# A change to a kernel

A Trainium2 kernel in raw Bass. Each change is traced through the code before it is run; then its result is given, and at the end why.

## The inputs

From the reference program:

~~~python
D_MODEL = 1024
BATCH = 1
SEQ = 512
DEPTH = 2
DEC_BATCH = 8
DEC_SEQ = 8
PAST_LEN = 4096
PAGE_SIZE = 128
D_PLE = 256
D_FF = 2816
D_HALF = D_MODEL // 2
H_A = 4
DK_A = D_HALF // H_A
DV_A = D_HALF // H_A
H_B = 4
DK_B = D_HALF // 2 // H_B
DV_B = D_HALF // H_B
GLA_RANK = 16
GLA_GATE_NORM = 16.0
H_C = 4
DK_C = D_MODEL // H_C
DV_C = 2 * D_MODEL // H_C
ROPE_THETA = 10000.0
CHUNK = 64
EPS = 1e-6
N_AB_LAYERS = (DEPTH + 1) // 2
N_RET_LAYERS = DEPTH // 2
AB_SIZES = (H_A * DK_A, H_A * DK_A, H_A * DV_A, H_A * DV_A,
            H_B * DK_B, H_B * DK_B, H_B * DV_B, GLA_RANK, H_B * DV_B)
RET_SIZES = (H_C * DK_C, H_C * DK_C, H_C * DV_C, H_C * DV_C)
kernel_name = "hgrn2_gla_retnet_macaron_step"
F32 = jnp.float32
_drawn_inputs = setup_inputs
def setup_inputs(seed: int = 0) -> dict:
    key = jax.random.key(seed)
    ks = iter(jax.random.split(key, 40))
    def nrm(shape, scale):
        return jax.random.normal(next(ks), shape, F32) * scale
    def gain(shape):
        return 1.0 + nrm(shape, 0.02)
    d_ab_in = sum(AB_SIZES)
    d_ret_in = sum(RET_SIZES)
    return {
        "x_prompt": nrm((BATCH, SEQ, D_MODEL), 1.0),
        "x_sample": nrm((DEC_BATCH, DEC_SEQ, D_MODEL), 1.0),
        "state_hgrn": nrm((N_AB_LAYERS, DEC_BATCH, H_A, DK_A, DV_A), 0.5),
        "state_gla": nrm((N_AB_LAYERS, DEC_BATCH, H_B, DK_B, DV_B), 0.5),
        "state_ret": nrm((N_RET_LAYERS, DEC_BATCH, H_C, DK_C, DV_C), 0.5),
        "p_prompt": nrm((DEPTH, BATCH, SEQ, D_PLE), 1.0),
        "p_sample": nrm((DEPTH, DEC_BATCH, DEC_SEQ, D_PLE), 1.0),
        "norm_ffn1": gain((DEPTH, D_MODEL)),
        "ffn1_w_in": nrm((DEPTH, D_MODEL, 2 * D_FF), D_MODEL ** -0.5),
        "ffn1_w_out": nrm((DEPTH, D_FF, D_MODEL), D_FF ** -0.5),
        "norm_mix": gain((DEPTH, D_MODEL)),
        "ab_w_in": nrm((N_AB_LAYERS, D_MODEL, d_ab_in), D_MODEL ** -0.5),
        "ab_w_gk2": nrm((N_AB_LAYERS, GLA_RANK, H_B * DK_B), GLA_RANK ** -0.5),
        "ab_b_gk": nrm((N_AB_LAYERS, H_B * DK_B), 0.1),
        "hgrn_lb_logits": nrm((N_AB_LAYERS + 1, H_A * DK_A), 0.5),
        "ab_gn_hgrn": gain((N_AB_LAYERS, DV_A)),
        "ab_gn_gla": gain((N_AB_LAYERS, DV_B)),
        "ab_w_out": nrm((N_AB_LAYERS, H_A * DV_A + H_B * DV_B, D_MODEL), D_MODEL ** -0.5),
        "ret_w_in": nrm((N_RET_LAYERS, D_MODEL, d_ret_in), D_MODEL ** -0.5),
        "ret_gn": gain((N_RET_LAYERS, DV_C)),
        "ret_w_out": nrm((N_RET_LAYERS, H_C * DV_C, D_MODEL), (H_C * DV_C) ** -0.5),
        "norm_ffn2": gain((DEPTH, D_MODEL)),
        "ffn2_w_in": nrm((DEPTH, D_MODEL, 2 * D_FF), D_MODEL ** -0.5),
        "ffn2_w_out": nrm((DEPTH, D_FF, D_MODEL), D_FF ** -0.5),
        "norm_ple": gain((DEPTH, D_MODEL)),
        "ple_w_gate": nrm((DEPTH, D_MODEL, D_MODEL), D_MODEL ** -0.5),
        "ple_w_proj": nrm((DEPTH, D_PLE, D_MODEL), D_PLE ** -0.5),
        "norm_final": gain((D_MODEL,)),
    }
def setup_inputs(seed=0):
    import zlib
    import numpy as np
    out = dict(_drawn_inputs(seed))
    spreads = {}
    factors = {'norm_ffn1': 3.616,
     'ab_gn_hgrn': 20.274,
     'ab_gn_gla': 20.114,
     'ret_gn': 61.032,
     'norm_ffn2': 5.853,
     'norm_ple': 64.0,
     'norm_final': 9.657}
    for name, (base, spread) in spreads.items():
        noise = np.random.default_rng([zlib.crc32(name.encode()), seed]).standard_normal(out[name].shape)
        drawn = base * np.exp(spread * noise) if base else spread * noise
        out[name] = __import__('jax').numpy.asarray(drawn.astype(out[name].dtype))
    for name, factor in factors.items():
        out[name] = (out[name] * factor).astype(out[name].dtype)
    return out
~~~

## The kernel

This version passes the check below. Parts that the changes do not touch are left out, as marked.

~~~python
import numpy as np
import concourse.bass as bass
import concourse.mybir as mybir
F32 = mybir.dt.float32
F32R = mybir.dt.float32r
I32 = mybir.dt.int32
ALU = mybir.AluOpType
ACT = mybir.ActivationFunctionType
P = 128
D = 1024
NB = D // P
TP, TS = 512, 64
T = TP + TS
TH = T // 2
NBAT, LS = 8, 8
# ... lines 16 to 49 left out
def closes(w):
    return w is not None and w.kind == "in" and (w.j % PART == PART - 1 or w.j == NTILE - 1)
# ... lines 52 to 81 left out
class Lin:
    def __init__(self, c, k=0, i=None, start=0):
        if i is None or isinstance(i, int):
# ... lines 85 to 98 left out
FROM_ONE = ("taken0", "taken1", "o_done", "oss", "orms", "ot", "omixl", "kl", "turned_out",
            "hid_low", "rkv", "rmix", "rnew", "ratt", "rturned_out")
def count(name, n):
    n = n if isinstance(n, Lin) else Lin(n)
    assert n.lowest() >= 0 and (not n.k or n.lowest() > 0 or name in FROM_ONE), name
    return (n + 1 if name in FROM_ONE else n).value()
def two(ap):
    return ap.rearrange("p (a b) -> p a b", a=2)
def build(nc, d, out):
    at = [16512]
    def sb(name, cols, dt=F32, where=None):
        n = int(np.prod(cols)) * 4
        if where is None:
# ... lines 112 to 114 left out
    ps = nc.alloc_psum_tensor("ps", [P, 8, 512], F32)
# ... lines 116 to 191 left out
    gU = sb("gU", [T])
# ... lines 193 to 199 left out
    decay = sb("decay", [2, T])
# ... lines 201 to 204 left out
    S0 = sb("S0", [NBAT, P])
    Sn = sb("Sn", [NBAT, P])
    vm = sb("vm", [2, NBAT, P])
# ... lines 208 to 256 left out
    def S(name):
        if name not in sems:
            sems[name] = nc.alloc_semaphore(name)
        return sems[name]
# ... lines 261 to 308 left out
    def pairs_at(units, c):
        w = units[c - 2] if 2 <= c < len(units) + 2 else None
        if w is None:
# ... lines 312 to 325 left out
    def tail_at(units, c):
        w = units[c - 2] if 2 <= c < len(units) + 2 else None
        if w is None or w.kind != "in" or w.j <= 3 * PART:
# ... lines 329 to 335 left out
    def per_group(name, ns):
        return {"sig": 4 if ns == 1 else 2, "scores": 8 * ns, "picked": 8 * ns, "qu": 8, "kl": 7, "u_up": 7,
                "l_up": 8, "turned": 2 * ns + 4, "turned_out": 2 * ns + 4, "s_step": 3, "S0_in": 16, "S_out": 32,
                "s_new": 1, "orr": 4}.get(name, ns)
# ... lines 340 to 351 left out
    def group_count(name, ns, i, pair, k):
        if ns == 1:
            return Lin(k, per_group(name, 1), i, 1)
        assert name not in ("k_ready", "q_ready")
        return Lin(H * per_group(name, 1) + pair * per_group(name, 2) + k)
    @block.sync
    def _(sp):
# ... lines 359 to 375 left out
        def unit_pieces(w, before):
            if before is None:
# ... lines 378 to 411 left out
    def _(pe):
# ... lines 413 to 423 left out
        def unit(n, u, rhs, K, w0=0, before=None, between=None, ks=None):
# ... lines 425 to 428 left out
            if before is None and between is None:
                product(s, w0, rhs, K, slot).then_inc(S("unit"), 1)
                return
            for k in ks or range(K):
                if before is not None:
# ... lines 434 to 443 left out
                if between is not None and k % 2 == 1:
                    between(k // 2)
# ... lines 446 to 455 left out
        def gated_group(ns, n, u, i, pair, previous_norm, following=True):
            G = lambda name, k: group_count(name, ns, i, pair, k)
            rows = [slice(0, P)] if ns == 1 else [slice(0, 64), slice(64, P)]
            def scores(lev):
# ... lines 460 to 474 left out
                if ns == 2 and lev <= 3:
                    if lev:
                        pe.wait_ge(S("picked"), count("picked", G("picked", 2 * lev)))
                    else:
                        pe.wait_ge(S("turned_out"), count("turned_out", G("turned_out", 0)))
                    sample(0).then_inc(S("first_sample"), 1)
                    pe.wait_ge(S("first_sample"), count("first_sample", 4 * pair + lev + 1))
                    sample(1)
                for s in range(ns):
                    j = lev * ns + s
                    bank = 4 + j % 2
                    if j >= 2:
                        pe.wait_ge(S("picked"), count("picked", G("picked", j - 1)))
# ... lines 488 to 494 left out
                    if ns == 1 and lev <= 3:
                        if j:
                            pe.wait_ge(S("picked"), count("picked", G("picked", j)))
# ... lines 498 to 500 left out
            def free_turn():
                reached = early(pe, count("turned_out", G("turned_out", turn[0])))
                pe.wait_ge(S("ones"), 1)
                pe.wait_ge(S("turned_out"), reached)
                turn[0] += 1
            def turn_tiles(src, prompt):
# ... lines 507 to 512 left out
                last.then_inc(S("turned"), 1)
# ... lines 514 to 518 left out
                if prompt:
                    pe.wait_ge(S("kl"), count("kl", G("kl", 7)))
                turn_tiles(kl[:, 0, :], prompt)
            def state_prompt():
                free_turn()
                for s in range(ns):
                    for c in range(CH):
                        last = nc.tensor.matmul(ps[rows[s], 7, c * P:(c + 1) * P], lhsT=klt[:, c, rows[s]],
                                                rhs=vt[:, s, c, :], start=True, stop=True)
                last.then_inc(S("turned"), 1)
            def state_sample():
                free_turn()
                pe.wait_ge(S("picked"), count("picked", G("picked", 8 * ns)))
                for s in range(ns):
                    pe.wait_ge(S("vm"), count("vm", G("vm", s + 1)))
                    for a in range(2):
                        last = nc.tensor.matmul(ps[rows[s], 6 + a, :], lhsT=klt[0:TS, CH, rows[s]],
                                                rhs=vm[0:TS, s, 4 * a:4 * a + 4, :], start=True, stop=True)
                last.then_inc(S("turned"), 1)
            def outputs(s):
                if s:
                    pe.wait_ge(S("orms"), count("orms", G("orms", s)))
# ... lines 541 to 546 stand in the diff
                                            start=True, stop=(c == 0))
                    if c:
                        last = nc.tensor.matmul(ps[:, 4, t], lhsT=St[rows[s], c - 1, :], rhs=qu[rows[s], 0, t],
                                                start=False, stop=True)
                last = nc.tensor.matmul(ps[:, 5, 0:TS], lhsT=vt[0:TS, s, CH, :], rhs=att[0:TS, s, TP:T],
                                        start=True, stop=True, skip_group_check=True)
                if s:
                    last.then_inc(S("own_tokens"), 1)
                    pe.wait_ge(S("own_tokens"), count("own_tokens", pair + 1))
                for b in range(NBAT):
                    t = slice(LS * b, LS * b + LS)
                    last = nc.tensor.matmul(ps[:, 5, t], lhsT=S0[rows[s], b, :],
                                            rhs=qu[rows[s], 0, TP + LS * b:TP + LS * b + LS],
                                            start=False, stop=True, skip_group_check=True)
                last.then_inc(S("o_done"), 1)
            v = lambda s, prompt: (lambda: turn_v(s, u + s, prompt))
            if ns == 1:
                between = {
                    (0, 0): [previous_norm], (0, 2): [lambda: scores(0)], (0, 3): [lambda: scores(1)],
                    (1, 0): [v(0, True), lambda: scores(2)], (1, 1): [v(0, False), lambda: scores(3)],
                    (1, 2): [lambda: scores(4)], (1, 3): [lambda: scores(5)],
                    (2, 0): [lambda: scores(6)], (2, 1): [lambda: scores(7)],
                    (2, 2): [lambda: turn_kl(True)], (2, 3): [lambda: turn_kl(False)],
                    (3, 0): [state_prompt], (3, 1): [state_sample], (3, 2): [lambda: outputs(0)],
                }
            else:
                between = {
                    (0, 0): [previous_norm], (0, 1): [lambda: scores(0)], (0, 3): [lambda: scores(1)],
                    (1, 0): [v(0, True)], (1, 1): [v(0, False)], (1, 2): [lambda: scores(2)],
                    (2, 0): [v(1, True)], (2, 1): [v(1, False)], (2, 2): [lambda: scores(3)],
                    (3, 0): [lambda: scores(4)], (3, 2): [lambda: scores(5)],
                    (4, 0): [lambda: scores(6)], (4, 1): [lambda: scores(7)],
                    (4, 2): [lambda: turn_kl(True)], (4, 3): [lambda: turn_kl(False)],
                    (5, 0): [state_prompt], (5, 1): [state_sample, lambda: outputs(0)],
                    (5, 2): [lambda: head_norm(ns, i, pair, 0)], (5, 3): [lambda: outputs(1)],
                }
            def put_in(k):
                def run(q):
# ... lines 585 to 590 stand in the diff
                for k in range(2 * ns, 2 * ns + 2):
                    unit(n + k, u + k, hin, NB, ks=range(NB - 2), between=put_in(k), before=mixed)
                    put_in(k)(3)
                head_norm(ns, i, pair, 1)
                for block in (NB - 2, NB - 1):
                    for k in range(2 * ns, 2 * ns + 2):
                        unit(n + k, u + k, hin, NB, ks=[block], before=mixed)
        def mixed(k):
            pe.wait_ge(S("omixl"), count("omixl", k + 1))
        def head_norm(ns, i, pair, s):
            pe.wait_ge(S("osq"), count("osq", group_count("osq", ns, i, pair, s + 1)))
            for a in range(2):
                last = nc.tensor.matmul(ps[:, 4 + a, 0:TH], lhsT=ones[:, :],
                                        rhs=hsq[max(s, 0)][:, a * TH:(a + 1) * TH], start=True, stop=True)
            last.then_inc(S("oss"), 1)
        def retention_head(n, u, i, before_last=False, last_head=False):
            R = lambda k, per: Lin(k, per, i)
            def turn_k(kk):
                pe.wait_ge(S("rturned_out"), count("rturned_out", R(kk, 6)))
                if kk == 0:
                    pe.wait_ge(S("rot_k0"), count("rot_k0", R(1, 1)))
                    pe.wait_ge(S("rot_k1"), count("rot_k1", R(1, 1)))
# ... lines 613 to 651 left out
            def old_states(r):
# ... lines 653 to 663 left out
                for kk in range(2):
                    for j in range(4):
                        b = BATCHES[4 * r + j]
                        last = nc.tensor.matmul(ps[32 * j:32 * j + 32, 7, :], lhsT=qd[:, kk, LS * b:LS * b + 32],
# ... lines 668 to 716 left out
            between = {
# ... lines 718 to 732 left out
            def put_in(k):
                def run(q):
                    for step in between.get((k, q), ()):
                        step()
                return run
            for k in range(8 if last_head else 12):
                unit(n + k, u + k, xin, NB, between=put_in(k))
            if last_head:
                projection(n + 8, u + 8, between={
# ... lines 742 to 746 left out
        def projection(n, u, ready=None, between={}):
            for m in range(NB):
                wait = lambda k: pe.wait_ge(S("rmixl"), count("rmixl", ready(k)))
                if m == 0 and ready is None:
                    pe.wait_ge(S("rmixl"), count("rmixl", 4 * (H - 1)))
                unit(n + m // 2, u + m, hin, 4, w0=4 * (m % 2), before=wait if m == 0 and ready else None)
                for step in between.get(m, ()):
                    step()
        def pair_product(w, q, free, reached, ready=None):
# ... lines 756 to 758 left out
            for k in range(w.pairs):
                if ready is not None:
# ... lines 761 to 768 left out
        def blocks_ready(w, units, t):
            f = w.v // N_UNITS
            if w is units[0]:
# ... lines 772 to 783 left out
        def first_unit(norm, n, u, quarter=2):
            def between(q):
                if q == quarter:
                    norm_sum(norm)
            unit(n, u, xin, NB, before=lambda k: pe.wait_ge(S("xl_made"), count("xl_made", NB * norm + k + 1)),
                 between=between)
        pe.wait_ge(S("ones"), count("ones", 1))
        for ph_ in phases:
# ... lines 792 to 820 left out
            elif ph_["kind"] == "ab":
# ... lines 822 to 841 left out
                gated_group(2, n, u, None, 1, lambda: head_norm(2, None, 0, 1), following=False)
# ... lines 843 to 863 left out
    def _(act):
# ... lines 865 to 887 left out
        def gated_group(ns, n, u, i, pair, previous, following):
            G = lambda name, k: group_count(name, ns, i, pair, k)
            rounds = [0]
            def turn_out(dst, prompt):
                rounds[0] += 1
                act.wait_ge(S("turned"), count("turned", G("turned", rounds[0])))
                if prompt:
                    src = ps[:, 7, :].rearrange("p (c k) -> p c k", c=CH)
                    nc.scalar.activation(dst[:, 0:CH, :], src, ACT.Copy).then_inc(S("turned_out"), 1)
                else:
                    nc.scalar.activation(dst[0:TS, CH, :], ps[0:TS, 7, 0:P], ACT.Copy).then_inc(S("turned_out"), 1)
# ... lines 899 to 940 left out
            if following:
                step(2 * ns)
            turn_out(klt, False)
            if following == "hgrn":
# ... lines 945 to 948 left out
            if ns == 2:
                head_root(ns, i, pair, 0)
                output(1)
            if following:
                step(2 * ns + 1)
            if following == "hgrn":
# ... lines 955 to 967 left out
        def decay_exp(p):
            act.wait_ge(S("gk_min"), count("gk_min", p + 1))
            nc.scalar.activation(decay[:, p, :], gkz[p], ACT.Exp, scale=1.0 / 16).then_inc(S("decay"), 1)
# ... lines 971 to 975 left out
        def ffn(norm, n, u, j0, units):
# ... lines 977 to 1015 left out
            def high(w, q):
# ... lines 1017 to 1020 left out
                if w is units[0] and q == 2:
# ... lines 1022 to 1143 left out
        def head_root(ns, i, pair, s):
            G = lambda name, k: group_count(name, ns, i, pair, k)
# ... lines 1146 to 1148 left out
        def heads_high(ns, i, pair, s, heads=None):
            G = lambda name, k: group_count(name, ns, i, pair, k)
            for r in heads or range(ns):
                q = s - ns + 1 + r
                act.wait_ge(S("omix"), count("omix", G("omix", q + 1)))
                dst = hid[0][:, i + q, :] if ns == 1 else hid[0][:, 4 + 2 * pair + q, :]
# ... lines 1155 to 1314 left out
    def _(dve):
# ... lines 1316 to 1327 left out
        def add_to_x(m, u, scale):
            dve.wait_ge(S("unit"), count("unit", u + 1))
            nc.vector.scalar_tensor_tensor(out=two(x[:, m, :]), in0=pair_of(u), scalar=scale, in1=two(x[:, m, :]),
                                           op0=ALU.mult, op1=ALU.add).then_inc(S(f"taken{u.mod(2)}"), 1)
# ... lines 1332 to 1341 left out
        def gated_group(ns, n, u, i, pair, previous, following):
            G = lambda name, k: group_count(name, ns, i, pair, k)
            U = gU[:, :] if ns == 1 else decay[:, pair, :]
            def picked(lev):
                for s in range(ns):
# ... lines 1347 to 1351 left out
                    if lev == 0:
# ... lines 1353 to 1356 left out
                        m = ident[:, :].unsqueeze(1).broadcast_to([P, CH, P])
                        nc.vector.tensor_tensor(dst, src, m, ALU.mult)
                        nc.vector.tensor_tensor(att[0:TS, s, TP:T], smp, ident[0:TS, 0:TS], ALU.mult)\
                            .then_inc(S("picked"), 1)
                        continue
                    dve.wait_ge(S("picked"), count("picked", G("picked", j)))
# ... lines 1363 to 1366 left out
                    m = masks[:, lev - 1, :].rearrange("p (b h) -> p b h", h=h).unsqueeze(1).broadcast_to([P, CH, b, h])
# ... lines 1368 to 1373 left out
                    last.then_inc(S("picked"), 1)
            def level(lev):
# ... lines 1376 to 1384 left out
                nc.vector.tensor_tensor(qu[:, lev % 2, 0:R // 2].rearrange("p (b h) -> p b h", h=h),
                                        left_right(gq[:, 0:R], h)[1], left_right(U[:, 0:R], h)[1], ALU.mult)\
# ... lines 1387 to 1389 left out
                v = U[:, 0:R].rearrange("p (b a h) -> p b a h", a=2, h=h)
                nc.vector.tensor_tensor(v[:, :, 1, :], v[:, :, 1, :],
                                        v[:, :, 0, h - 1:h].broadcast_to([P, R // (2 * h), h]), ALU.mult)\
# ... lines 1393 to 1405 left out
            picked(0)
# ... lines 1407 to 1409 left out
            picked(1)
# ... lines 1411 to 1415 left out
            picked(2)
            invert(2)
            level(4)
            if ns == 2:
                dve.wait_ge(S("turned"), count("turned", G("turned", 2)))
# ... lines 1421 to 1423 left out
                picked(3)
# ... lines 1425 to 1429 left out
                picked(4)
# ... lines 1431 to 1433 left out
                picked(5)
                level(7)
                gated(1)
            else:
                picked(3)
# ... lines 1439 to 1444 left out
                picked(4)
# ... lines 1446 to 1448 left out
                picked(5)
                level(7)
                gated(0)
            picked(6)
            dve.wait_ge(S("scores"), count("scores", G("scores", 7 * ns)))
            dve.wait_ge(S("u_up"), count("u_up", G("u_up", 7)))
            nc.vector.tensor_tensor(qu[:, 0, :], gq[:, :], U, ALU.mult).then_inc(S("qu"), 1)
            picked(7)
            if following:
                split(n + (2 * ns + 2))
                if following == "hgrn":
                    scaled(kz[:, :], u + 2 * ns)
                else:
                    dve.wait_ge(S("kl"), count("kl", G("kl", 7)))
                    scaled(gk[:, :], u + 2 * ns)
            k = 2 * ns + 3
            dve.wait_ge(S("turned"), count("turned", G("turned", k)))
            for c in range(CH):
                src = ps[:, 7, c * P:(c + 1) * P]
                if c == 0:
                    nc.vector.tensor_copy(St[:, 0, :], src).then_inc(S("s_step"), 1)
                    continue
                dve.wait_ge(S("s_step"), count("s_step", G("s_step", c)))
                last = nc.vector.scalar_tensor_tensor(out=St[:, c, :], in0=St[:, c - 1, :],
# ... lines 1473 to 1486 stand in the diff
                split(n + (2 * ns + 3))
                if following == "hgrn":
                    scaled(qz[:, :], u + 2 * ns + 1)
                    queries_ready(i, 1)
                else:
                    dve.wait_ge(S("unit"), count("unit", u + (2 * ns + 2)))
# ... lines 1493 to 1498 stand in the diff
                past(dve, "head_gated", HEAD // 2 * f + k // 2)
                dve.wait_ge(S("unit"), count("unit", u + (k + 1)))
                nc.vector.tensor_tensor(dst[:, :, :], pair_of(u + k), two(rinv[:, :]), ALU.mult)\
                    .then_inc(S(f"taken{(u + k).mod(2)}"), 1)
            def head_gated(t):
                k = u + (2 * t + 1)
                dve.wait_ge(S("head_silu"), HEAD // 2 * f + t + 1)
                past(dve, "hb_low", 45 * f)
                dve.wait_ge(S(f"taken{k.mod(2)}"), count(f"taken{k.mod(2)}", k.div(2) + 1))
                nc.vector.tensor_tensor(hb[:, t // 2, 2 * (t % 2):2 * (t % 2) + 2, :], fa[:, :, :], fb[:, :, :], ALU.mult)\
                    .then_inc(S("head_gated"), 1)
            def x_normed(k):
                past(dve, "xt_low", 2 * KP * f + 2 * k - 2)
                for b in range(2):
                    nc.vector.scalar_tensor_tensor(out=xs[:, k % 2, 2 * b:2 * b + 2, :], in0=two(x[:, 2 * k + b, :]),
                                                   scalar=gains[:, norm, 2 * k + b:2 * k + b + 1], in1=two(rinv[:, :]),
                                                   op0=ALU.mult, op1=ALU.mult).then_inc(S("xn"), 1)
            def x_low(k, sums):
                b, s = (slice(3, 7), slice(4, 8)) if sums else (slice(0, 3), slice(1, 4))
                dve.wait_ge(S("xt_lift"), 2 * KP * f + count_x.index((k, sums)) + 1)
                nc.vector.tensor_tensor(xt[1][:, k, b, :], ps[:, 4:4 + s.stop - s.start, 0:TH], xt[0][:, k, b, :],
# ... lines 1520 to 1522 left out
            def low(w, q):
# ... lines 1524 to 1528 left out
                if w is units[0] and q in (1, 5, 6):
# ... lines 1530 to 1538 left out
            def add_half(w, q, m, a):
# ... lines 1540 to 1543 left out
                nc.vector.scalar_tensor_tensor(out=x_, in0=bank(w, q), scalar=0.5, in1=x_,
                                               op0=ALU.mult, op1=ALU.add).then_inc(S(f"out{q}"), 1)
            def first_sum(w):
# ... lines 1547 to 1552 left out
                nc.vector.tensor_tensor(fa[:, 1, :], bank(w, 2), snap_a[:, :], ALU.add).then_inc(S("out2"), 1)
            def second_sum(w):
# ... lines 1555 to 1560 left out
                nc.vector.tensor_tensor(c22[:, :], bank(w, 7), snap_z[:, :], ALU.add).then_inc(S("out7"), 1)
# ... lines 1562 to 1570 left out
            def third_sum(w):
# ... lines 1572 to 1577 left out
                nc.vector.tensor_tensor(fa[:, 0, :], bank(w, 3), snap_u[:, w.v % 2, :], ALU.add).then_inc(S("out3"), 1)
            def fa_free(w):
                if w is units[0]:
# ... lines 1581 to 1583 left out
            def hb_free(w):
                pair = w.j // 2 - 2
                if pair >= 0:
                    dve.wait_ge(S("hb_low"), 5 * (9 * f + pair) + 5)
# ... lines 1588 to 1756 left out
        def keys_ready(i, ahead):
            h = i + ahead
            dve.wait_ge(S("sig"), count("sig", group_count("sig", 1, i, None, 4 * ahead + 2)))
            nc.vector.tensor_scalar(gU[:, :], s1[:, :], one_lb_at(h), lb_at(h), ALU.mult, ALU.add)
            nc.vector.tensor_scalar(gk[:, :], s2[:, :], one_lb_at(h), None, ALU.mult).then_inc(S("k_ready"), 1)
        def queries_ready(i, ahead):
            dve.wait_ge(S("sig"), count("sig", group_count("sig", 1, i, None, 4 * ahead + 3)))
            nc.vector.tensor_tensor(gq[:, :], gq[:, :], qz[:, :], ALU.mult).then_inc(S("q_ready"), 1)
        def root_inverse(ns, i, pair, s, quarter):
# ... lines 1766 to 1769 left out
            dve.wait_ge(S("orms"), count("orms", group_count("orms", ns, i, pair, q + 1)))
            nc.vector.reciprocal(hsq[r][:, o:o + w], hsq[r][:, o:o + w]).then_inc(S("orr"), 1)
        def heads_output(ns, i, pair, s, heads=None):
            G = lambda name, k: group_count(name, ns, i, pair, k)
# ... lines 1774 to 1807 left out
        def retention_head(n, u, i, before_last=False, last_head=False):
            R = lambda k, per: Lin(k, per, i)
            def picked(j):
# ... lines 1811 to 1818 left out
            def new_states(q, kk):
                dve.wait_ge(S("rkv"), count("rkv", R(2 * q + kk + 1, 8)))
                for a in range(2):
                    st = state(2 * q + a, last_head)[:, kk, :]
                    nc.vector.scalar_tensor_tensor(out=st, in0=st, scalar=gam, in1=ps[:, 6 + a, :],
                                                   op0=ALU.mult, op1=ALU.add).then_inc(S("rnew"), 1)
            for k in range(4):
                picked(k)
# ... lines 1827 to 1833 left out
            for gb in range(4):
                for q, kk in ((), ((0, 0), (0, 1), (1, 0)), ((1, 1),), ((2, 0), (2, 1)))[gb]:
                    new_states(q, kk)
                if gb == 0:
                    picked(4)
# ... lines 1839 to 1844 left out
            def centred():
                dve.wait_ge(S("rmean"), count("rmean", R(1, 1)))
                for vb in range(4):
                    nc.vector.scalar_tensor_tensor(out=two(ro[:, vb, :]), in0=ps[:, 4:6, 0:TH], scalar=-1.0 / 512,
                                                   in1=two(ro[:, vb, :]), op0=ALU.mult, op1=ALU.add)\
# ... lines 1850 to 1888 left out
            turned = lambda: rotate(u + 8, lambda k, per: R(k + per, per), rv, rk, "rot_k0", 2, 3)
            if before_last:
                turned()
                return
            for m in range(NB):
                if m == 2:
                    turned()
# ... lines 1896 to 1905 left out
        nc.vector.tensor_tensor(lbs, lbe[:, 0:4], lbe[:, 4:8], ALU.add).then_inc(S("lb"), 1)
# ... lines 1907 to 1911 left out
        nc.vector.tensor_scalar(one_lb, lb, -1.0, 1.0, ALU.mult, ALU.add).then_inc(S("lb"), 1)
# ... lines 1913 to 1915 left out
        for m in range(NB):
# ... lines 1917 to 1919 left out
            if m == 1:
                nc.vector.tensor_tensor(sqsum[:, :], sq[:, 0, :], sq[:, 1, :], ALU.add).then_inc(S("sqsum"), 1)
            elif m:
                dve.wait_ge(S("sqsum"), count("sqsum", m - 1))
                nc.vector.tensor_tensor(sqsum[:, :], sqsum[:, :], sq[:, m % 2, :], ALU.add)\
                    .then_inc(S("sqsum"), 1)
        for ph_ in phases:
# ... lines 1927 to 1939 left out
            elif ph_["kind"] == "ab":
# ... lines 1941 to 1946 left out
                split(n + 3)
                scaled(kz[:, :], u + 1)
                dve.wait_ge(S("gkz"), count("gkz", 1))
                for p in range(2):
                    nc.vector.tensor_scalar(two(gkz[p]), ps[:, 4 + 2 * p:6 + 2 * p, 0:TH], bgk[:, p:p + 1], None,
                                            ALU.add).then_inc(S("gkz_out"), 1)
                keys_ready(0, 0)
                split(n + 4)
                scaled(qz[:, :], u + 2)
                queries_ready(0, 0)
                n, u = n + 3, u + 3
                gated_group(1, n, u, 0, None, None, "hgrn")
                with dve.Fori(1, H - 1) as i:
                    gated_group(1, Lin(n.c, 4, i, 1), Lin(u.c, 4, i, 1), i, None,
                                (1, i, None, -1), "hgrn")
                gated_group(1, n + 4 * (H - 1), u + 4 * (H - 1), H - 1, None,
                            (1, H - 2, None, 0), "gla")
                n, u = n + 4 * H, u + 4 * H
                gated_group(2, n, u, None, 0, (1, H - 1, None, 0), "gla")
                n, u = n + N_GLA, u + N_GLA
                gated_group(2, n, u, None, 1, (2, None, 0, 1), None)
                for r in range(2):
# ... lines 1969 to 1974 stand in the diff
                    split(n + (m + 2))
                    if m:
                        norm_low(norm + 1, m - 1)
                norm_low(norm + 1, NB - 1)
            elif ph_["kind"] == "ret":
                dve.wait_ge(S("rope_in"), count("rope_in", 32))
                queries_keys(n, u, lambda k, per: Lin(k))
                rotate(u, lambda k, per: Lin(k), rv, rk, "rot_k0", 2, 3)
                with dve.Fori(0, H - 2) as i:
                    retention_head(Lin(n.c + 4, N_RET, i), Lin(u.c + 4, 12 + NB, i), i)
                retention_head(n + (4 + (H - 2) * N_RET), u + (4 + (H - 2) * (12 + NB)), H - 2, before_last=True)
                n, u = n + (H - 1) * N_RET, u + (4 + (H - 1) * (12 + NB) - NB)
                retention_head(n, u, H - 1, last_head=True)
                for m in range(NB):
                    add_to_x(m, u + (8 + NB + m), 1.0)
                    if m % 2 == 1 and m < NB - 1:
                        split(n + (14 + m // 2))
                    if m:
                        norm_low(norm + 1, m - 1)
                norm_low(norm + 1, NB - 1)
                split(n + (13 + NB // 2))
            else:
# ... lines 1997 to 2008 left out
                for m in range(NB):
# ... lines 2010 to 2015 left out
                    nc.vector.tensor_tensor(x[:, m, :], x[:, m, :], pt[:, m % 2, :], ALU.add).then_inc(S("p_added"), 1)
# ... lines 2017 to 2028 left out
    def _(pool):
        def norm_total(norm):
            for m in range(1, NB):
                pool.wait_ge(S("sq"), count("sq", NB * norm + m + 1))
                if m == 1:
                    if norm:
                        pool.wait_ge(S("norm_sum"), count("norm_sum", norm))
                    nc.gpsimd.tensor_tensor(sqsum[:, :], sq[:, 0, :], sq[:, 1, :], ALU.add).then_inc(S("sqsum"), 1)
                else:
                    pool.wait_ge(S("sqsum"), count("sqsum", 7 * norm + m - 1))
                    nc.gpsimd.tensor_tensor(sqsum[:, :], sqsum[:, :], sq[:, m % 2, :], ALU.add)\
                        .then_inc(S("sqsum"), 1)
        def gated_group(ns, u, i, pair, previous):
            G = lambda name, k: group_count(name, ns, i, pair, k)
            U = gU[:, :] if ns == 1 else decay[:, pair, :]
            reached = early(pool, count("turned_out", G("turned_out", 0)))
            pool.wait_ge(S("ones"), 1)
            pool.wait_ge(S("turned_out"), reached)
            pool.wait_ge(S("o_done"), count("o_done", G("o_done", 0)))
            if ns == 1:
                pool.dma_start(S0[:, :, :], d["s_hgrn"][i]).then_inc(S("S0_in"), 16)
            else:
                pool.dma_start(S0[:, :, :], d["s_gla"][pair]).then_inc(S("S0_in"), 16)
# ... lines 2052 to 2056 left out
            if ns == 2:
                pool.wait_ge(S("decay"), count("decay", 2))
            for lev in range(1, NLEV + 1):
# ... lines 2060 to 2062 left out
                if lev > 1:
                    if lev > 3:
                        pool.wait_ge(S("scores"), count("scores", G("scores", (lev - 1) * ns)))
                    elif lev == 2:
                        pool.wait_ge(S("turned_out"), count("turned_out", G("turned_out", 0)))
                    pool.wait_ge(S("kl_pad"), 1)
                    nc.gpsimd.tensor_tensor(left_right(kl[:, lev % 2, 0:R], h)[0], left_right(gk[:, 0:R], h)[0],
                                            left_right(gL[:, 0:R], h)[0], ALU.mult).then_inc(S("kl"), 1)
                    pool.wait_ge(S("kl"), count("kl", G("kl", lev - 1)))
                    pool.wait_ge(S("u_up"), count("u_up", G("u_up", lev - 1)))
                lv = gL[:, 0:R].rearrange("p (b a h) -> p b a h", a=2, h=h)
                uv = U[:, 0:R].rearrange("p (b a h) -> p b a h", a=2, h=h)
                nc.gpsimd.tensor_tensor(lv[:, :, 0, :], lv[:, :, 0, :],
                                        uv[:, :, 1, h - 1:h].broadcast_to([P, R // (2 * h), h]), ALU.mult)\
                    .then_inc(S("l_up"), 1)
                if lev == 6 and previous:
                    heads_low(*previous)
                if lev == 4:
                    for s in range(ns):
                        pool.wait_ge(S("turned_out"), count("turned_out", G("turned_out", 2 * s + 2)))
                        nc.gpsimd.tensor_tensor(
                            vm[0:TS, s, :, :], vt[0:TS, s, CH, :].unsqueeze(1).broadcast_to([TS, NBAT, P]),
                            batch_of[0:TS, :].unsqueeze(2).broadcast_to([TS, NBAT, P]), ALU.mult)\
                            .then_inc(S("vm"), 1)
            pool.wait_ge(S("l_up"), count("l_up", G("l_up", 8)))
            pool.wait_ge(S("scores"), count("scores", G("scores", 7 * ns)))
            nc.gpsimd.tensor_tensor(kl[:, 0, :], gk[:, :], gL[:, :], ALU.mult).then_inc(S("kl"), 1)
            reached = early(pool, count("turned_out", G("turned_out", 2 * ns + 3)))
            pool.wait_ge(S("ones"), 1)
# ... lines 2092 to 2097 stand in the diff
            dst = out["hgrn_s"][i] if ns == 1 else out["gla_s"][pair]
            pool.dma_start(dst, Sn[:, :, :]).then_inc(S("S_out"), 16)
        def heads_low(ns, i, pair, s):
            G = lambda name, k: group_count(name, ns, i, pair, k)
            for r in range(ns):
                q = s - ns + 1 + r
                pool.wait_ge(S("omixh"), count("omixh", G("omixh", q + 1)))
                if ns == 1:
                    hi, lo = hid[0][:, i + q, :], hid[1][:, i + q, :]
# ... lines 2107 to 2113 stand in the diff
                dst = [xs[:, k % 2, 4 + b, :] for b in range(4)]
                done = 4 * (KP * f + k)
                pool.wait_ge(S("xn"), 2 * KP * f + 2 * k + 2)
                nc.gpsimd.tensor_tensor(dst[0], src[0], src[1], ALU.subtract).then_inc(S("xt_sum"), 1)
                pool.wait_ge(S("xt_sum"), done + 1)
                nc.gpsimd.tensor_tensor(dst[1], src[2], dst[0], ALU.subtract).then_inc(S("xt_sum"), 1)
                nc.gpsimd.tensor_tensor(dst[2], src[2], src[0], ALU.subtract).then_inc(S("xt_sum"), 1)
                pool.wait_ge(S("xt_sum"), done + 2)
                nc.gpsimd.tensor_tensor(dst[3], src[3], dst[1], ALU.subtract).then_inc(S("xt_sum"), 1)
            def high(w, q):
                c = slice(0, w.pairs * P)
                if q == 4:
                    half_landed(pool, w, "2")
                    src = half(w.n + 1, 1)
                else:
                    pool.wait_ge(S("sum"), reached(SUM_ORDER, w, {7: 3, 5: 1, 6: 2, 3: 4}[q]))
                    src = half(w.n + 1, 0) if q == 7 else wsum[:, {5: 0, 6: 1, 3: 2}[q], :]
                if w.v:
                    product_done(pool, before(w), q)
                if w is units[0] and q in (7, 3, 4):
                    pool.wait_ge(S("unit"), u + (HEAD - 1 if q == 7 else HEAD))
                nc.gpsimd.tensor_copy(slot(w, q, 0)[:, c], src[:, c]).then_inc(S("pool_high"), 1)
            def weight_sum(w, s):
                c = slice(0, w.pairs * P)
                a11, a12, a21, a22 = half(w.n, 0), half(w.n, 1), half(w.n + 1, 0), half(w.n + 1, 1)
                if s == 1:
# ... lines 2140 to 2142 left out
                    out_, in0, in1, op = wsum[:, 0, :], a21, a22, ALU.add
# ... lines 2144 to 2186 left out
        def rotate(u, R, src, dst, k, a, done):
# ... lines 2188 to 2194 left out
            nc.gpsimd.tensor_tensor(dst[:, 1, :], dst[:, 1, :], rtp[:, :], ALU.add).then_inc(S(done), 1)
        def retention_head(u, i, before_last=False, last_head=False):
            R = lambda k, per: Lin(k, per, i)
            def second_states():
# ... lines 2199 to 2201 left out
                for b in range(4, NBAT):
# ... lines 2203 to 2205 left out
                    pool.dma_start(state(b, last_head), d["s_ret"][Lin(BATCHES[b], NBAT, i).value()]).then_inc(S("rS1_in"), 16)
# ... lines 2207 to 2211 left out
            nc.gpsimd.tensor_tensor(qd[:, :, 0:TS], rq[:, :, TP:T], qdec.unsqueeze(1).broadcast_to([P, 2, TS]), ALU.mult)\
# ... lines 2213 to 2217 left out
            nc.gpsimd.tensor_tensor(kdm[0:TS, :, :], kd[0:TS, CH, :].unsqueeze(1).broadcast_to([TS, 4, 2 * P]),
                                    row_of[0:TS, :].unsqueeze(2).broadcast_to([TS, 4, 2 * P]), ALU.mult)\
# ... lines 2220 to 2222 left out
            def next_states(b):
# ... lines 2224 to 2226 left out
                pool.dma_start(rS0[:, b, :, :], d["s_ret"][Lin(BATCHES[b] + NBAT, NBAT, i).value()])\
# ... lines 2228 to 2233 left out
            for q in range(4):
# ... lines 2235 to 2237 left out
                for b in (2 * q, 2 * q + 1):
                    pool.dma_start(out["ret_s"][Lin(BATCHES[b], NBAT, i).value()], state(b, last_head))\
# ... lines 2240 to 2250 left out
                pool.wait_ge(S("rmixh"), count("rmixh", R(vb + 1, 4)))
                nc.gpsimd.tensor_tensor(hid[1][:, vb, :], ro[:, vb, :], hid[0][:, vb, :], ALU.subtract)\
                    .then_inc(S("rmixl"), 1)
            if not last_head:
                rotate(u + 8, lambda k, per: R(k + per, per), rv, rk, 3, 2, "rot_k1")
            pool.wait_ge(S("rSt_stored"), count("rSt_stored", R(16, 16)))
        nc.gpsimd.memset(ones[:, :], 1.0).then_inc(S("ones"), 1)
        for ph_ in phases:
            norm = ph_["norm"]
            if ph_["kind"] == "ffn":
                ffn(ph_["j"] // TAIL, ph_["u"], ph_["units"])
            elif ph_["kind"] == "ab":
                pool.wait_ge(S("hid_low"), count("hid_low", ph_["j"]))
                pool.wait_ge(S("norm_sum"), count("norm_sum", norm + 1))
                pool.dma_start(masks[:, :, :], d["masks"]).then_inc(S("masks_in"), 16)
                nc.gpsimd.memset(kl[:, :, :], 0.0).then_inc(S("kl_pad"), 1)
                pool.dma_start(gk2, d["gk2"]).then_inc(S("gk2_in"), 16)
                pool.wait_ge(S("small_in"), count("small_in", 32))
                u0 = ph_["u"]
                gated_group(1, Lin(u0 + 3), 0, None, None)
                with pool.Fori(1, H) as i:
# ... lines 2272 to 2278 stand in the diff
                pool.dma_start(sinT[:, :], d["sinT"]).then_inc(S("rope_in"), 16)
                for b in range(4):
                    pool.dma_start(rS0[:, b, :, :], d["s_ret"][BATCHES[b]]).then_inc(S(f"rS0_in{b}"), 16)
                pool.dma_start(sel[:, :], d["sel"]).then_inc(S("sel_in"), 16)
                nc.gpsimd.memset(qd[:, :, TS:TS + 32], 0.0).then_inc(S("qd_pad"), 1)
                pool.wait_ge(S("rope_in"), count("rope_in", 32))
                load_tables(0)
                u0 = Lin(ph_["u"])
                rotate(u0, lambda k, per: Lin(k), rz, rq, 1, 1, "rot_q1")
                rotate(u0, lambda k, per: Lin(k), rv, rk, 3, 2, "rot_k1")
                with pool.Fori(0, H - 2) as i:
                    retention_head(Lin(ph_["u"] + 4, 12 + NB, i), i)
                retention_head(u0 + (4 + (H - 2) * (12 + NB)), H - 2, before_last=True)
                retention_head(u0 + (4 + (H - 1) * (12 + NB) - NB), H - 1, last_head=True)
                for b in range(4):
                    pool.wait_ge(S(f"rS0_in{b}"), count(f"rS0_in{b}", 16 * H))
                    pool.wait_ge(S(f"rS_out{b}"), count(f"rS_out{b}", 16 * H))
                pool.wait_ge(S("rS1_in"), count("rS1_in", 64 * H))
                pool.wait_ge(S("rS1_out"), count("rS1_out", 64 * H))
            else:
                pool.wait_ge(S("hid_low"), count("hid_low", ph_["j"]))
# ... lines 2300 to 2304 left out
def _weight_stream(a):
# ... lines 2306 to 2314 left out
    def pair(w, k0, pairs, c1, c2):
# ... lines 2316 to 2320 left out
    def ffn(w_in, w_out):
# ... lines 2322 to 2324 left out
        for u in ffn_units(0, 0):
            if u.kind == "in":
                pair(w_in, 0, KP, u.j * P, DFF + u.j * P)
            else:
                pair(w_out, PART * u.part, PART // 2, 2 * u.m * P, (2 * u.m + 1) * P)
# ... lines 2330 to 2371 left out
def _constants():
# ... lines 2373 to 2380 left out
    pos = np.concatenate([np.arange(TP), PAST + np.tile(np.arange(LS), NBAT)]).astype(np.float32)
    ang = (inv[:, None] * pos[None, :]).astype(np.float32).astype(np.float64)
    ctab = np.zeros((H, P, CT), np.float32)
    for h in range(H):
# ... lines 2385 to 2388 left out
        ctab[h, 0:TS, TP:TP + TS] = np.where((s // LS == t // LS) & (t >= s), np.exp(lg * (t - s)) / 16, 0)
        ctab[h, :, TP + TS:TP + 2 * TS] = np.exp(lg * (np.arange(TS) % LS + 1))[None, :]
# ... lines 2391 to 2393 left out
        ctab[h, 0:TS, o + CH] = np.exp(lg * (LS - 1 - np.arange(TS) % LS)) / 16
        ctab[h, :, o + CH + 1] = np.exp(lg * LS)
    sel = np.zeros((P, 2 * TS + 4), np.float32)
    for j, b in enumerate(BATCHES):
        for t in range(LS):
            sel[32 * (j % 4) + t, j // 4 * TS + LS * b + t] = 1
    sel[0:TS, 2 * TS:] = np.arange(TS)[:, None] % 32 // LS == np.arange(4)[None, :]
    return {"masks": masks, "sel": sel, "cosT": np.cos(ang).astype(np.float32), "sinT": np.sin(ang).astype(np.float32),
            "ctab": ctab, "ident": np.eye(P, dtype=np.float32)}
def kernel(**inputs):
# ... lines 2404 to 2418 left out
    small[0:TS, 16:24] = np.arange(TS)[:, None] // LS == np.arange(NBAT)[None, :]
    s_ret = a["state_ret"][0].transpose(1, 0, 2, 3).reshape(H * NBAT, 2, P, 4 * P).transpose(0, 2, 1, 3)
    s_gla = a["state_gla"][0].reshape(NBAT, 2, 2, 64, P).transpose(1, 2, 3, 0, 4).reshape(2, P, NBAT, P)
# ... lines 2422 to 2432 left out
    shapes = {"yT": (NB, P, T), "hgrn_p": (H, P, P), "gla_p": (2, P, P), "ret_p": (H, P, 2, 4 * P),
              "hgrn_s": (H, P, NBAT, P), "gla_s": (2, P, NBAT, P), "ret_s": (H * NBAT, P, 2, 4 * P)}
# ... lines 2435 to 2440 left out
    return (c(y[:TP]).reshape(1, TP, D), c(y[TP:]).reshape(NBAT, LS, D),
            r["hgrn_p"].reshape(1, 1, H, P, P), r["gla_p"].reshape(1, 1, H, 64, P),
            c(r["ret_p"].transpose(0, 2, 1, 3)).reshape(1, 1, H, 2 * P, 4 * P),
            c(r["hgrn_s"].transpose(2, 0, 1, 3)).reshape(1, NBAT, H, P, P),
            c(r["gla_s"].reshape(2, 2, 64, NBAT, P).transpose(3, 0, 1, 2, 4)).reshape(1, NBAT, H, 64, P),
            c(r["ret_s"].reshape(H, NBAT, P, 2, 4 * P).transpose(1, 0, 3, 2, 4)).reshape(1, NBAT, H, 2 * P, 4 * P))
~~~

## The check

Each version is built for the chip and then run in the instruction-level simulator with its race detector on. The run must end, and the outputs must be finite and agree with the reference within bounds. A version can fail by a data race, a semaphore race, a deadlock, NaN or inf, wrong values, a read of memory that it has not written, or a refusal by the build. The simulator fills memory that was never written with NaN and refuses most reads of bytes that still belong to an earlier tile.

## Change 1, to the kernel above

~~~diff
--- before.py
+++ after.py
@@ -541,6 +541,9 @@
                 else:
                     pe.wait_ge(S("qu"), count("qu", G("qu", 8)))
                     pe.wait_ge(S("S0_in"), count("S0_in", G("S0_in", 16)))
+                    if not following:
+                        pe.wait_ge(S("picked"), count("picked", G("picked", 8 * ns)))
+                        pe.wait_ge(S("turned_out"), count("turned_out", G("turned_out", 2 * ns + 3)))
                 for c in range(CH):
                     t = slice(c * P, (c + 1) * P)
                     last = nc.tensor.matmul(ps[:, 4, t], lhsT=vt[:, s, c, :], rhs=att[:, s, t],
@@ -585,6 +588,8 @@
                     for step in between.get((k, q), ()):
                         step()
                 return run
+            if not following:
+                between[5, 1], between[5, 3] = between[5, 1][1:], between[5, 3] + [state_sample]
             for k in range(2 * ns + (2 if following else 0)):
                 unit(n + k, u + k, xin, NB, between=put_in(k))
             if not following:
@@ -1473,14 +1478,9 @@
                                                       scalar=U[:, c * P + P - 1:c * P + P], in1=src,
                                                       op0=ALU.mult, op1=ALU.add)
                 last.then_inc(S("turned_out" if c == CH - 1 else "s_step"), 1)
-            dve.wait_ge(S("S0_in"), count("S0_in", G("S0_in", 16)))
-            Tb = U[:, TP:T].rearrange("p (b t) -> p b t", t=LS)[:, :, LS - 1:LS].broadcast_to([P, NBAT, P])
-            nc.vector.tensor_tensor(Sn[:, :, :], S0[:, :, :], Tb, ALU.mult).then_inc(S("s_new"), 1)
-            dve.wait_ge(S("s_new"), count("s_new", G("s_new", 1)))
-            dve.wait_ge(S("turned"), count("turned", G("turned", k + 1)))
-            nc.vector.tensor_tensor(Sn[:, :, :].rearrange("p (a b) k -> p a (b k)", a=2),
-                                    Sn[:, :, :].rearrange("p (a b) k -> p a (b k)", a=2), ps[:, 6:8, :], ALU.add)\
-                .then_inc(S("turned_out"), 1)
+            if not following:
+                return
+            sample_states(ns, i, pair)
             if following == "hgrn":
                 keys_ready(i, 1)
             if following:
@@ -1493,6 +1493,18 @@
                     nc.vector.scalar_tensor_tensor(out=two(gq[:, :]), in0=pair_of(u + (2 * ns + 1)), scalar=0.125,
                                                    in1=two(rinv[:, :]), op0=ALU.mult, op1=ALU.mult)\
                         .then_inc(S(f"taken{(u + (2 * ns + 1)).mod(2)}"), 1)
+        def sample_states(ns, i, pair):
+            G = lambda name, k: group_count(name, ns, i, pair, k)
+            U = gU[:, :] if ns == 1 else decay[:, pair, :]
+            k = 2 * ns + 3
+            dve.wait_ge(S("S0_in"), count("S0_in", G("S0_in", 16)))
+            Tb = U[:, TP:T].rearrange("p (b t) -> p b t", t=LS)[:, :, LS - 1:LS].broadcast_to([P, NBAT, P])
+            nc.vector.tensor_tensor(Sn[:, :, :], S0[:, :, :], Tb, ALU.mult).then_inc(S("s_new"), 1)
+            dve.wait_ge(S("s_new"), count("s_new", G("s_new", 1)))
+            dve.wait_ge(S("turned"), count("turned", G("turned", k + 1)))
+            nc.vector.tensor_tensor(Sn[:, :, :].rearrange("p (a b) k -> p a (b k)", a=2),
+                                    Sn[:, :, :].rearrange("p (a b) k -> p a (b k)", a=2), ps[:, 6:8, :], ALU.add)\
+                .then_inc(S("turned_out"), 1)
         def ffn(norm, n, u, j0, units):
             f = j0 // TAIL
             def head_scaled(dst, k):
@@ -1969,6 +1981,7 @@
                     root_inverse(2, None, 1, 1, 2 * r)
                     root_inverse(2, None, 1, 1, 2 * r + 1)
                     heads_output(2, None, 1, 1, heads=[r])
+                sample_states(2, None, 1)
                 n, u = n + 4, u + 4
                 for m in range(NB):
                     add_to_x(m, u + m, 1.0)
@@ -2092,6 +2105,8 @@
             pool.wait_ge(S("turned_out"), reached)
             dst = out["hgrn_p"][i] if ns == 1 else out["gla_p"][pair]
             pool.dma_start(dst, St[:, CH - 1, :]).then_inc(S("S_out"), 16)
+            if pair == 1:
+                heads_low(2, None, 1, 1)
             reached = early(pool, count("turned_out", G("turned_out", 2 * ns + 4)))
             pool.wait_ge(S("ones"), 1)
             pool.wait_ge(S("turned_out"), reached)
@@ -2107,7 +2122,8 @@
                 else:
                     hi, lo = hid[0][:, 4 + 2 * pair + q, :], hid[1][:, 4 + 2 * pair + q, :]
                 nc.gpsimd.tensor_tensor(lo, hout[r], hi, ALU.subtract).then_inc(S("omixl"), 1)
-            pool.wait_ge(S("S_out"), count("S_out", G("S_out", 32 * (s + 1) // ns)))
+            if pair != 1:
+                pool.wait_ge(S("S_out"), count("S_out", G("S_out", 32 * (s + 1) // ns)))
         def ffn(f, u, units):
             def x_sums(k):
                 src = [xs[:, k % 2, b, :] for b in range(4)]
@@ -2272,7 +2288,7 @@
                     gated_group(1, Lin(u0 + 3, 4, i, 1), i, None, (1, i, None, -1))
                 gated_group(2, Lin(u0 + 3 + 4 * H), None, 0, (1, H - 1, None, 0))
                 gated_group(2, Lin(u0 + 3 + 4 * H + N_GLA), None, 1, (2, None, 0, 1))
-                heads_low(2, None, 1, 1)
+                pool.wait_ge(S("S_out"), count("S_out", group_count("S_out", 2, None, 1, 32)))
             elif ph_["kind"] == "ret":
                 pool.wait_ge(S("hid_low"), count("hid_low", ph_["j"]))
                 pool.dma_start(cosT[:, :], d["cosT"]).then_inc(S("rope_in"), 16)
~~~

### Trace

1. The hunks in order.
 - PE `outputs(0)`, only when `not following`: adds waits on `picked` and `turned_out`.
 - PE `between`: `state_sample` (banks 6 and 7, `klt`, `vm`) leaves (5,1) and goes to the end of (5,3).
 - DVE `gated_group`: the `S0_in`/`Sn`/banks 6-7 block becomes `sample_states`, with a `return` when `not following`.
 - DVE: new `sample_states`, which uses `S0`, `Sn`, `U`, `s_new`, `turned`, `turned_out`.
 - DVE `ab` phase: calls `sample_states(2, None, 1)` after the two `heads_output` calls.
 - Pool `gated_group`: `heads_low(2, None, 1, 1)` goes between the `St` store and the wait for `turned_out` 2*ns+4, when `pair == 1`.
 - Pool `heads_low`: skips the `S_out` wait for pair 1.
 - Pool `ab` phase: the old `heads_low` call becomes a plain `S_out` wait.

2. Which group changes? PE passes `following=False` only for `gated_group(2, n, u, None, 1, ...)`, and DVE passes `None` for the same group. Pool tests `pair == 1`; hgrn groups have `pair` None and the first GLA group has 0. The three engines therefore alter the same group. `between[5, 1]` exists because ns is 2, and the slice `[1:]` leaves `outputs(0)`. The item assignment precedes every `unit` call, and `run` reads the same dict.

3. Does (5,3) still run? For k = 4, 5 the unit has `ks=range(NB - 2)`, which is 0..5. `between(k // 2)` fires at 1, 3, 5, giving q = 0, 1, 2, and `put_in(k)(3)` follows. PE order is then `state_prompt` at (5,0), `outputs(0)`, `head_norm` 0, `outputs(1)`, `state_sample`, `head_norm` 1, then blocks 6 and 7.

4. `outputs(0)` lost the waits that `state_sample` made ahead of it. Those were `free_turn()` and `picked` 8*ns = 16. The turn number at `state_sample`: two v turns per head give 0..3, kl gives 4 and 5, `state_prompt` 6, `state_sample` 7. The old wait was thus `turned_out` G(7). The new one is 2*ns+3 = 7, and `picked` G(16) is restored word for word. Increment 7 is DVE's last `St` step (`"turned_out" if c == CH - 1`), so `St`, `att`, and banks 4/5 after the last scores are covered. The third lost wait, `vm`, concerns only `state_sample`, which keeps it. `qu` and `S0_in` waits stay in `outputs(0)`.

5. Semaphore totals. `turned` has 8 per group: `state_prompt` gives 7 and `state_sample` gives 8. DVE waits for k = 7 in the group and k+1 = 8 in `sample_states`. `turned_out` 8 comes from `sample_states`. Could increment 8 satisfy a wait meant for 7 too soon? It follows `turned` 8, which follows PE's own wait for 7, so no. `s_new` is 4 + 1 + 1 = 6, from the same formula as before. The index is None here, so these counts are constants.

6. Deadlock around DVE: `heads_output` now comes before `sample_states`. Head 1's root needs `orms`, which needs `oss` from `head_norm` 1, and that comes after `state_sample` on PE. `state_sample` needs `turned_out` 7 (DVE, before the `return`), `picked` 16 and `vm` 2, all produced earlier. DVE then finds `turned` 8 already on its way. No cycle appears on the printed lines.

7. Deadlock around Pool: `heads_low` waits for `omixh`, which ACT raises after `omix`, which comes from DVE's `heads_output`, ahead of `sample_states`. Pool then raises `omixl` to the values for blocks 6 and 7, which lets PE finish the split units. Only afterwards does Pool wait for `turned_out` 8. What DVE needs from Pool between these, such as `vm`, `kl`, `l_up` and `S0_in`, is all earlier in Pool's program. The chain closes.

8. `S_out`: pair 1 issues 16 for `St` and 16 for `Sn`. Had `heads_low` kept its wait for 32 it would have stuck before the second store was issued; `if pair != 1` removes it. The final wait, `group_count("S_out", 2, None, 1, 32)`, is the value the old wait had (32*2//2). Pair 0's `heads_low`, run at lev 6 of pair 1, still waits for pair 0's 32, so `Sn` and `St` are stored before pair 1 reaches its later `kl` increments and hence before DVE rewrites them.

9. Banks 6 and 7. PE writes them in `state_sample` after DVE's read of bank 7 for `St` (`turned_out` 7). `head_norm` and `outputs` use banks 4 and 5. The Trainium skill's PSUM page makes any two engines in one bank and quadrant a collision, so the next PE writer of 6/7 matters. The output units drain through `add_to_x`, which DVE issues after `sample_states`; VectorE's queue is strict FIFO by the same page. The next norm depends on x after `add_to_x`, so an FFN write of those banks that needs it comes later. The slot formula is left out, but `taken0`/`taken1` with `pair_of` show two rotating slots.

10. Lifetimes have grown: `klt` and `vm` are read after both `outputs`, while `S0`, `decay[:, 1]` and `Sn` are used after `heads_output`. Could `hout` or `hsq` share their bytes? Pair 0's last head is normalised and written out while pair 1 has `S0` loaded, `decay[:, 1]` live and `vm` made at lev 4, so the passing code already keeps `hout` apart from most of these. Whether `hsq` overlaps `klt` rests on allocation lines left out; nothing printed suggests it. `hout` and the reciprocals come after `oss`, and so after PE has read `klt` and `vm`; TensorE matmuls complete in program order.

11. `Sn` store against the next phase: Pool enters the FFN only after the `S_out` wait, as before, and the old wait also came after the `omixl` increments, so `omixl` never carried that order. Sync's prefetch guards are left out.

12. Dropped code and operands. After the `return`, everything remaining in DVE's group stood under `if following`, so no `split` or `taken` is lost. The moved operands are unchanged: `Sn` from SBUF plus banks 6-7, one PSUM input. `sample_states` rebuilds `U` as `decay[:, 1, :]`.

13. Weighing: waits, counts and cross-engine order close. The riskiest new access is `outputs(0)` reading `St` without `state_sample` ahead of it, closed by `turned_out` 2*ns+3. The remaining doubt is memory overlay in unprinted lines. The forecast is that the version passes.

Verdict before the run: it passes the check (chance of passing: 81 in 100).

### Result

The version passed the check.

## Why change 1 passed

A near version failed with a data race:

~~~text
RaceCondition: Single-core race (core 0)
READ(att_104) without proper synchronization with prior op WRITE(att_104) which is DVE instruction #875, but this READ is only synchronized with DVE instructions through #874.
Prior Instruction I-30266 : DVE CopyPredicated wait:S[picked]>=62 out=[dt.float32@att_104_set+64:[[1152, 128], [128, 4], [1, 64]]] in=[dt.int32@masks_110_set+384:[[448, 128], [0, 4], [1, 64]], dt.float32@ps_set+2048:[[4096, 128], [1, 256]]]  update:S[picked]++1
[cut]
~~~

From that version to this one:

~~~diff
--- before.py
+++ after.py
@@ -542,4 +542,7 @@
                     pe.wait_ge(S("qu"), count("qu", G("qu", 8)))
                     pe.wait_ge(S("S0_in"), count("S0_in", G("S0_in", 16)))
+                    if not following:
+                        pe.wait_ge(S("picked"), count("picked", G("picked", 8 * ns)))
+                        pe.wait_ge(S("turned_out"), count("turned_out", G("turned_out", 2 * ns + 3)))
                 for c in range(CH):
                     t = slice(c * P, (c + 1) * P)
@@ -2120,5 +2123,5 @@
                     hi, lo = hid[0][:, 4 + 2 * pair + q, :], hid[1][:, 4 + 2 * pair + q, :]
                 nc.gpsimd.tensor_tensor(lo, hout[r], hi, ALU.subtract).then_inc(S("omixl"), 1)
-            if pair is None:
+            if pair != 1:
                 pool.wait_ge(S("S_out"), count("S_out", G("S_out", 32 * (s + 1) // ns)))
         def ffn(f, u, units):
~~~

The easiest break was the new PE order. Moving `state_sample` behind `outputs(1)` took three waits out from ahead of `outputs(0)`: its `free_turn()`, `picked` at `G("picked", 8 * ns)`, and `vm`. `outputs(0)` reads `att[:, s, t]` and `St`, and its own waits, `qu` and `S0_in`, cover neither. DVE raises `qu` before it issues `picked(7)`.

The near version lacks the two added waits. Its message shows this gap: the unordered write to `att` waits on `picked>=62`. Four hgrn groups give 32 and pair 0 gives 16, so pair 1 starts at 48; 62 is j = 14, level 7, head 0. The read is ordered only through #874, likely the `qu` multiply just before; the reader is likely the `rhs=att[:, s, t]` matmul of `outputs(0)`, since the message does not print it.

Here `picked` must reach 48 + 16 = 64 first, and `turned_out` 7 covers the last `St` step. In the kernel before the change, `state_sample` ran ahead of `outputs(0)` and carried both waits.

The near version's `if pair is None` also skipped pair 0's `S_out` wait, which `if pair != 1` keeps; the part of the message shown names no fault from that.

The rule, from the message, is that a read must be synchronized with the prior write.

On a chip. No chip run of this version is shown, and a pass in the simulator leaves that open.

The trace in hindsight. The forecast was right. Step 4 decided it: it listed the three waits lost from ahead of `outputs(0)` and matched `picked` 16 and `turned_out` 7 to the buffers read. One argument in step 10 is false: it puts `hout` and the reciprocals after `oss`, and so after PE's reads of `klt` and `vm`. The `oss` of head 0 comes from `head_norm` 0, which by step 3's own order runs before `state_sample`, so it gives no such order for head 0. The other steps hold on the printed lines. Step 13 named `St` as the riskiest access, while the near run failed on `att`, which step 4 had also listed as covered. Step 9 rested on a slot formula left out, step 10 on allocation lines left out, and step 11 on unprinted prefetch guards. The pass settles those doubts for the simulated run only.

To carry over. When a block is moved later on an engine's queue, list the waits it made and check that each earlier reader that relied on them is still covered by a wait ahead of it, down to the last write of each buffer it reads.
